# A change to a kernel

A Trainium2 kernel in raw Bass. Each change is traced through the code before it is run; then its result is given, and at the end why.

## The inputs

From the reference program:

~~~python
D_MODEL = 1024
BATCH = 1
SEQ = 1024
DEPTH = 1
DEC_BATCH = 8
DEC_SEQ = 1
PAST_LEN = 8192
PAGE_SIZE = 128
LRU_W = D_MODEL
LRU_HEADS = 16
LRU_BLOCK = LRU_W // LRU_HEADS
LRU_C = 8.0
CONV_W = 4
SSD_INNER = D_MODEL
SSD_HEADS = 16
SSD_HEAD_DIM = SSD_INNER // SSD_HEADS
SSD_GROUPS = 2
SSD_STATE = 128
SSD_CHUNK = 128
SSD_CONV_DIM = SSD_INNER + 2 * SSD_GROUPS * SSD_STATE
MIX_W = LRU_W + SSD_INNER
IN_COLS = 2 * LRU_W + SSD_INNER + SSD_CONV_DIM + SSD_HEADS
SPLITS = (LRU_W, 2 * LRU_W, 2 * LRU_W + SSD_INNER, 2 * LRU_W + SSD_INNER + SSD_CONV_DIM)
N_EXPERT_GROUPS = 4
EXPERTS_PER_GROUP = 8
N_EXPERTS = N_EXPERT_GROUPS * EXPERTS_PER_GROUP
TOP_K = 2
D_FF_EXPERT = D_MODEL // 2
MOE_BLOCK = 128
N_MOD = 6
LN_EPS = 1e-5
RMS_EPS = 1e-6
kernel_name = 'hymba_rglru_ssd_hmoe_step'
~~~

The reference program's inputs, by name, type and shape:

~~~text
x_prompt: float32 [1, 1024, 1024]
x_sample: float32 [8, 1, 1024]
c_prompt: float32 [1, 1024]
c_sample: float32 [8, 1024]
state_lru_conv: float32 [1, 8, 3, 1024]
state_lru_h: float32 [1, 8, 1024]
state_ssd_conv: float32 [1, 8, 3, 1536]
state_ssd: float32 [1, 8, 16, 64, 128]
w_ada: float32 [1, 1024, 6144]
b_ada: float32 [1, 6144]
w_in: float32 [1, 1024, 4624]
lru_conv_w: float32 [1, 4, 1024]
lru_conv_b: float32 [1, 1024]
lru_wa: float32 [1, 16, 64, 64]
lru_ba: float32 [1, 16, 64]
lru_wx: float32 [1, 16, 64, 64]
lru_bx: float32 [1, 16, 64]
lru_lambda: float32 [1, 1024]
lru_norm_g: float32 [1, 1024]
ssd_conv_w: float32 [1, 4, 1536]
ssd_conv_b: float32 [1, 1536]
ssd_dt_bias: float32 [1, 16]
ssd_a_log: float32 [1, 16]
ssd_d: float32 [1, 16]
ssd_norm_g: float32 [1, 1024]
w_out: float32 [1, 2048, 1024]
ln1_g: float32 [1, 1024]
ln1_b: float32 [1, 1024]
w_rg: float32 [1, 1024, 4]
b_rg: float32 [1, 4]
w_re: float32 [1, 1024, 32]
b_re: float32 [1, 32]
w_gate: float32 [1, 32, 1024, 512]
w_up: float32 [1, 32, 1024, 512]
w_down: float32 [1, 32, 512, 1024]
ln2_g: float32 [1, 1024]
ln2_b: float32 [1, 1024]
~~~

## The kernel

This version passes the check below. Parts that the changes do not touch are left out, as marked.

~~~python
from contextlib import ExitStack
import numpy as np
import concourse.bass as bass
from concourse import mybir
F32 = mybir.dt.float32
F32R = mybir.dt.float32r
I32 = mybir.dt.int32
U32 = mybir.dt.uint32
ALU = mybir.AluOpType
ACT = mybir.ActivationFunctionType
AX = mybir.AxisListType
P = 128
# ... lines 13 to 25 left out
NE = 32
# ... lines 27 to 29 left out
CAP = 32
NOV = 64
# ... lines 32 to 42 left out
    def __init__(self, eng, sem, base=0):
        self.eng, self.sem, self.base, self.n = eng, sem, base, 0
# ... lines 45 to 48 left out
def build_step(nc, x_prompt, x_sample, c_prompt, c_sample, state_lru_conv, state_lru_h, state_ssd_conv,
# ... lines 50 to 59 left out
    with ctx:
        NTT = NT + 1
        NBLK = NE + NOV + 8
        NO_TOKEN = 4096
        QW = P // CAP
        DQ = D // QW
# ... lines 66 to 81 left out
        qidx = sb("qidx", [P, NBLK])
# ... lines 83 to 186 left out
        itmp = at(47400, NBLK).bitcast(I32)
# ... lines 188 to 190 left out
        def sem(name):
            s = nc.alloc_semaphore(name)
            in_first.append(s)
            return s
# ... lines 195 to 308 left out
        vector_once = sem("vector_once")
# ... lines 310 to 320 left out
        with nc.Block() as block:
            @block.sync
            def _(sp):
                sp.dma_start(cin[0:1, :], c_prompt).then_inc(c_loaded, 16)
                sp.dma_start(cin[1:9, :], c_sample).then_inc(c_loaded, 16)
                def load_w(col, b):
                    sp.dma_start(wsl[b], win_t[:, :, bass.ds(col, P)]).then_inc(w_loaded[b], 16)
# ... lines 328 to 426 left out
            def _(gp):
# ... lines 428 to 461 left out
                gp.iota(itmp[:, 0:NBLK], pattern=[[1, NBLK]], base=0, channel_multiplier=0).then_inc(gc, 1)
                gp.iota(tokid, pattern=[[QW * P, NTT]], base=0, channel_multiplier=QW).then_inc(gc, 1)
                step.n += 2
                gp.wait_ge(gc, step.n)
                step(gp.tensor_scalar(tokv[:, :], tokid, -float(QW * NO_TOKEN), None, ALU.add))
# ... lines 467 to 469 left out
                step(gp.tensor_scalar(tokS[:, 1, :], tokv[:, :], float(QW * (SEQ + DEC)), None, ALU.add))
                step(gp.affine_select(out=tokS[:, 1, :], in_=tokS[:, 1, :], compare_op=ALU.is_ge, fill=0.0,
                                      base=SEQ + DEC - 1, pattern=[[-P, NTT]], channel_multiplier=-1))
                gp.tensor_scalar(desc[:, :], itmp[:, 0:EG], -1.0, float(EG), ALU.mult, ALU.add).then_inc(gpsimd_once, 1)
# ... lines 474 to 478 left out
                with gp.Fori(0, 4) as i:
                    for b in range(2):
                        gp.wait_ge(xo_ready[b], i + 1)
                        gp.dma_start(x_d[bass.ds(i * 2 + b, 1), :, :].rearrange("a p t -> (a p) t"),
                                     xo[b]).then_inc(xo_stored[b], 16)
                        gp.wait_ge(xo_stored[b], i * 16 + 16)
                        gp.sem_inc(pool_gate, 1)
# ... lines 486 to 567 left out
            def _(act):
# ... lines 569 to 589 left out
                def conv_tile(b, r, t):
# ... lines 591 to 603 left out
                    act.activation(cso[:, bass.ds(t + KT, 1), 0:3].rearrange("p a k -> p (a k)"),
                                   xb2[b][:, SEQ:SEQ + 3], ACT.Copy).then_inc(al, 1)
                    act.activation(cso[:, bass.ds(t + KT, 1), 3:27].rearrange("p a (r k) -> p (a r) k", k=3),
# ... lines 607 to 955 left out
            def _(ve):
# ... lines 957 to 1060 left out
                def conv_tile(b, r, t, out):
                    ve.tensor_copy(cur2[b][:, :], PT2[:, bass.ds(t, 1), :].rearrange("p a c -> p (a c)"))\
# ... lines 1063 to 1090 left out
                with ve.Fori(0, 2) as i:
                    for b in range(2):
                        w_low(b, i + 5)
                        conv_tile(b, i + 4, i * 2 + (8 + b),
                                  BC[:, bass.ds(i * 2 + b, 1), :].rearrange("p a t -> p (a t)"))
# ... lines 1096 to 1254 left out
        nc.clear_and_free_semaphores(in_first)
        nc.all_engine_barrier()
        first.close()
        sb("second_place", [P, 18432 + 11520])
        rs = [sb(f"rs{b}", [P, 2]) for b in range(2)]
        sel = sb("sel", [P, 2, DEC])
        wr = sb("wr", [P, KT, 36])
        brb = sb("brb", [P, 36])
        Lg = sb("Lg", [P, NTT, 36])
        gat = sb("gat", [P, 2, NTT])
        gsm = sb("gsm", [P, 12, NTT])
        rowidx = sb("rowidx", [P, P])
        slot_step = sb("slot_step", [P, NE])
        down_step = sb("down_step", [P, NE])
        fixed = sb("fixed", [P, NE])
        rank_at = sb("rank_at", [P, NE])
        lane = sb("lane", [P, 2])
        lane_int = sb("lane_int", [P, 2], I32)
        unit_of = sb("unit_of", [P, 4])
        icur = [sb(f"icur{b}", [P, 1], I32) for b in range(2)]
        scur = [sb(f"scur{b}", [P, 1], I32) for b in range(2)]
        mv2 = [sb(f"mv2{b}", [P, 2]) for b in range(2)]
        sd2 = [sb(f"sd2{b}", [P, 2]) for b in range(2)]
        def at2(off, *dims, parts=P):
            return at(off, *dims, parts=parts, base=arena2)
        def at4(off, *dims, parts=P):
            return at(off, *dims, parts=parts, base=big_end)
        ySs = at4(3072, 2 * KT, 32)
        ysum = at4(4096, 2, P)
        rowint = at4(4480, P).bitcast(I32)
        V, vT, O = at2(0, D), at2(1024, KT, P), at2(2048, D)
        R0 = 3072
        gate1, ln1g, ln1b, sc2, sh2 = [at2(R0 + 1024 * i, D) for i in range(5)]
        X = [at2(8192 + 1024 * b, D) for b in range(2)]
        dpart = at4(3584, 512)
        ysD4 = at2(11264, 2, 2, 32)
        ysDq = at2(11392, 2 * KT, DEC)
        gtmp = [at2(R0 + 2048 + NE * NTT * i, NTT, NE) for i in range(7)]
        gon = at(10240, 4 * NTT, EG, base=arena2).rearrange("p (a t) e -> p a t e", a=4)
        cnt = at2(10528, 6, NE)
        key, picked, here_units, here, columns, starts = [at2(11264 + NE * i, NE, parts=NE) for i in range(6)]
        inrow = at2(0, 2 * NTT, P)
        intok = at2(R0, 2 * NTT, NBLK)
# ... lines 1298 to 1303 stand in the diff
        hT, hth, h1 = [at2(5888 + 128 * i, 2, 2 * CAP) for i in range(3)]
        yo = [at2(6272 + DQ * b, DQ) for b in range(2)]
        xT = at2(6784, 2, P)
        xg = [at2(9040 + DQ * b, DQ) for b in range(2)]
        idxT, idxS = [at2(9552 + NBLK * i, NBLK).bitcast(I32) for i in range(2)]
        ctl = at2(9552 + 2 * NBLK, 4 * NBLK + 3 * NE + 1).bitcast(I32)
        def at5(off, *dims, parts=P):
            return at(off, *dims, parts=parts, base=ring)
        RING = 4
        xf = [at2(7040, D), at2(10496, D)] + [at5(GU_AT[1] + D * i, D) for i in range(7)]
        gate2 = at5(GU_AT[1] + 7 * D, D)
        ln2g, ln2b, gate2d = [at5(DN_AT[1] + D * i, D) for i in range(3)]
        dg = [[at5(DN_AT[1] + 3 * D + 256 * s + 128 * a, P) for a in range(2)] for s in range(RING)]
        f12 = [[at5(GU_AT[2] + 2048 * s + 1024 * a, D) for a in range(2)] for s in range(RING)]
        def sem(name):
            return ctx.enter_context(nc.semaphore("late_" + name))
        pool_gate = sem("pool_gate")
        gc = sem("gpsimd_step")
        icur_ready = sem("icur_ready")
        eT_mm = sem("eT_mm")
        xT_ready = sem("xT_ready")
        hb_ready = sem("hb_ready")
        hth_ready = sem("hth_ready")
        h1_ready = sem("h1_ready")
        hT_mm = sem("hT_mm")
        hT_ready = sem("hT_ready")
        yo_ready = sem("yo_ready")
        scur_ready = sem("scur_ready")
        rows2n_loaded = sem("rows2n_loaded")
        diag_ready = sem("diag_ready")
        fsum_mm = sem("fsum_mm")
        fsum_read = sem("fsum_read")
        fin_ready = sem("fin_ready")
        half_scaled = sem("half_scaled")
        halves_summed = sem("halves_summed")
        fsq_ready = sem("fsq_ready")
        fvar_ready = sem("fvar_ready")
        fstd_ready = sem("fstd_ready")
        frec_ready = sem("frec_ready")
# ... lines 1343 to 1349 stand in the diff
        up_copied = sem("up_copied")
        down_copied = sem("down_copied")
        gu_mm = sem("gu_mm")
        down_mm = sem("down_mm")
        xg_loaded = [sem(f"xg_loaded{b}") for b in range(2)]
        yo_stored = [sem(f"yo_stored{b}") for b in range(2)]
        f_loaded = [sem(f"f_loaded{s}") for s in range(RING)]
        xf_loaded = [sem(f"xf_loaded{t}") for t in range(NTT)]
        gate2d_loaded = sem("gate2d_loaded")
        y_stored = sem("y_stored")
        fl = sem("row_tile_step")
        wh_ready = sem("wh_ready")
        wl_ready = sem("wl_ready")
        yh_ready = sem("yh_ready")
        yl_ready = sem("yl_ready")
        ysq_ready = sem("ysq_ready")
        ysum_ready = sem("ysum_ready")
        rows1_loaded = sem("rows1_loaded")
        drow_loaded = sem("drow_loaded")
        ysd_zeroed = sem("ysd_zeroed")
        ysdh_ready = sem("ysdh_ready")
        ysdq_ready = sem("ysdq_ready")
        ysds_ready = sem("ysds_ready")
        sel_made = sem("sel_made")
        xr_used = sem("xr_used")
        pa_mm = sem("pa_mm")
        pb_mm = sem("pb_mm")
        ssq_mm = sem("ssq_mm")
        rsq_ready = sem("rsq_ready")
        rs_ready = sem("rs_ready")
        pa_read = sem("pa_read")
        pb_read = sem("pb_read")
        lst_ready = sem("lst_ready")
        lnv_ready = sem("lnv_ready")
        lns_ready = sem("lns_ready")
        xp1_ready = sem("xp1_ready")
        v_ready = sem("v_ready")
        wr_loaded = sem("wr_loaded")
        vt_mm = sem("vt_mm")
        vT_ready = sem("vT_ready")
        lg_mm = sem("lg_mm")
        y_loaded = [sem(f"y_loaded{b}") for b in range(3)]
        xr_loaded = [sem(f"xr_loaded{b}") for b in range(2)]
        xp1_stored = [sem(f"xp1_stored{b}") for b in range(2)]
# ... lines 1394 to 1397 left out
        (RANK_MM, UNITS_MM, START_MM, TOKT_MM, CTL_MM, TOKS_MM) = \
            (1, 2, 3, 4, 5, 6)
        vector_once = sem("vector_once")
        (RSEL_READY, A_READY, RANK_READY, HERE_READY, START_READY, APART_READY, UNIT_READY, IDX_READY, CTL_READY,
         IDXS_READY) = (2, 4, 5, 6, 7, 8, 9, 10, 11, 12)
# ... lines 1403 to 1407 left out
        CTL_E = 4 * NBLK
# ... lines 1409 to 1423 left out
        with nc.Block() as block:
            @block.sync
            def _(sp):
# ... lines 1427 to 1430 left out
                    sp.dma_start(yraw[h % 3], y_d[s * KT:(s + 1) * KT, :, t * P:(t + 1) * P].rearrange("k p t -> p k t"))\
                        .then_inc(y_loaded[h % 3], 16)
                def load_x(q):
                    if q >= 2:
                        sp.wait_ge(v_ready, q - 1)
                        sp.wait_ge(xp1_stored[q % 2], 16 * (q // 2))
                    if q == QD:
                        sp.dma_start(X[q % 2][0:DEC, :], x_sample[:, 0, :]).then_inc(xr_loaded[q % 2], 16)
                    else:
                        sp.dma_start(X[q % 2], x_prompt[0, first_row(q):first_row(q) + P, :]).then_inc(xr_loaded[q % 2], 16)
                wo_t = w_out[0].rearrange("(s k p) n -> s p k n", s=2, p=P)
                sp.sem_inc(y_loaded[0], 16)
                sp.sem_inc(y_loaded[2], 16)
                sp.wait_ge(y_last, 16)
                load_half(1)
                for h in range(2):
                    sp.dma_start(wo_raw[:, 8192 + 4096 * h:12288 + 4096 * h].rearrange("p (k n) -> p k n", k=4),
                                 wo_t[0][:, 4 * h:4 * h + 4, :]).then_inc(wo_loaded[2 + h], 16)
                for dst, src in ((gate1, mod_d[0:1, 2 * D:3 * D]), (ln1g, ln1_g), (ln1b, ln1_b),
                                 (sc2, mod_d[0:1, 4 * D:5 * D]), (sh2, mod_d[0:1, 3 * D:4 * D])):
                    sp.dma_start(dst, src.to_broadcast([P, D])).then_inc(rows1_loaded, 16)
                    if dst is gate1:
                        load_x(0)
                load_x(1)
                for dst, src in ((wr[:, :, 0:NG], w_rg[0]), (wr[:, :, NG:NG + NE], w_re[0])):
                    sp.dma_start(dst, src.rearrange("(k p) n -> p k n", p=P)).then_inc(wr_loaded, 16)
                sp.dma_start(brb[:, 0:NG], b_rg.to_broadcast([P, NG])).then_inc(wr_loaded, 16)
                sp.dma_start(brb[:, NG:NG + NE], b_re.to_broadcast([P, NE])).then_inc(wr_loaded, 16)
                for q in range(NTT - 1):
                    if q + 1 != QD:
                        for h in (2 * ORDER[q + 1], 2 * ORDER[q + 1] + 1):
                            if h >= 3:
                                load_half(h)
                    if q + 1 >= 2:
                        load_x(q + 1)
                def expert_at(x):
                    if x < FIRST:
                        return x
                    return sp.value_load(ctl[0:1, CTL_O + x:CTL_O + x + 1], min_val=0, max_val=NE - 1)
                def load_gate_up(x, e):
                    s, w = ((x - 1) % 3, GU_AT[(x - 1) % 3]) if x else (3, 0)
                    for i, src in enumerate((w_gate, w_up)):
# ... lines 1473 to 1480 stand in the diff
                    return sp.value_load(ctl[0:1, CTL_E + x - 1:CTL_E + x], min_val=2, max_val=NBLK)
                def copied_gate_up(x):
                    return sp.value_load(ctl[0:1, CTL_G + x - 1:CTL_G + x], min_val=2 * QW, max_val=QW * NBLK)
                sp.wait_ge(pa_mm, NTT)
                load_gate_up(0, expert_at(0))
                sp.wait_ge(pb_mm, NTT)
                load_down(0, expert_at(0))
                for x in (1, 2):
                    load_gate_up(x, expert_at(x))
# ... lines 1490 to 1517 stand in the diff
                for t in range(NT):
                    sp.dma_start(xf[t], xp1_d[t * P:(t + 1) * P, :]).then_inc(xf_loaded[t], 16)
                sp.dma_start(gate2, mod_d[0:1, 5 * D:6 * D].to_broadcast([P, D])).then_inc(rows2n_loaded, 16)
                sp.dma_start(xf[NT][0:DEC, :], xp1_d[SEQ:SEQ + DEC, :]).then_inc(xf_loaded[NT], 16)
                sp.wait_ge(down_copied, copied_down(NE - 2))
                for dst, src in ((ln2g, ln2_g), (ln2b, ln2_b)):
                    sp.dma_start(dst, src.to_broadcast([P, D])).then_inc(rows2n_loaded, 16)
                sp.dma_start(gate2d[0:DEC, :], mod_d[1:9, 5 * D:6 * D]).then_inc(gate2d_loaded, 16)
                pairs = sp.value_load(ctl[0:1, CTL_N:CTL_N + 1], min_val=NE // 2 - 1, max_val=(NE + NOV) // 2 - 1)
                def load_f(t, rows):
                    for a in range(2):
                        row = a * (SEQ + DEC) + t * P
                        sp.dma_start(f12[t % RING][a][0:rows, :], f_d[row:row + rows, :])\
                            .then_inc(f_loaded[t % RING], 16)
                for b in range(2):
                    sp.wait_ge(yo_stored[b], pairs * 16 + 16)
                for t in range(RING):
                    load_f(t, P)
                for t in range(NTT):
                    if t + RING < NTT:
                        sp.wait_ge(fin_ready, t + 1)
                        load_f(t + RING, P if t + RING < NT else DEC)
                    if t > 0:
                        sp.wait_ge(y_ready, t)
                        sp.dma_start(y_prompt[0, (t - 1) * P:t * P, :], xf[t - 1]).then_inc(y_stored, 16)
                sp.wait_ge(y_ready, NTT)
                sp.dma_start(y_sample[:, 0, :], xf[NT][0:DEC, :]).then_inc(y_stored, 16)
                sp.wait_ge(y_stored, 16 * NTT)
                sp.wait_ge(out_stored, 16 * 7)
            @block.gpsimd
            def _(gp):
                step = Chain(gp, gc)
                step(gp.iota(rowint, pattern=[[0, QW], [1, CAP]], base=0, channel_multiplier=0))
                step(gp.tensor_copy(rowidx[:, :], rowint))
                step(gp.iota(lane_int[:, 0:1], pattern=[[1, 1]], base=0, channel_multiplier=1))
                step(gp.memset(lane[:, 1:2], float(QW * NO_TOKEN)))
                for i in range(1, QW):
                    step(gp.memset(lane[CAP * i:CAP * i + CAP, 1:2], float(QW * NO_TOKEN + i)))
                for e in range(3):
# ... lines 1557 to 1562 stand in the diff
                middle = rank_at[:, FIRST:FIRST + EVERY * NBIG].rearrange("p (i j) -> p i j", i=NBIG)
                step(gp.iota(big_at, pattern=[[-1, NBIG]], base=FIRST + NBIG - 1, channel_multiplier=0))
                step(gp.iota(small_at, pattern=[[EVERY - 1, NBIG], [1, EVERY - 1]], base=FIRST + NBIG, channel_multiplier=0))
                step(gp.tensor_copy(rank_at[:, :], eidx[:, :]))
                step(gp.tensor_copy(middle[:, :, 0], big_at))
                step(gp.tensor_copy(middle[:, :, 1:EVERY], small_at))
                step(gp.tensor_scalar(fixed[:, :], eidx[:, :], -1.0, float(NE - 1), ALU.mult, ALU.add))
                for e in range(FIRST - 1):
                    step(gp.memset(fixed[:, e:e + 1], 2.0 ** 17 * (FIRST - e)))
                gp.memset(fixed[:, FIRST - 1:FIRST], 2.0 ** 17).then_inc(gpsimd_once, 1)
                gp.memset(ySs, 0.0).then_inc(ysd_zeroed, 1)
                gp.memset(ysD4, 0.0).then_inc(ysd_zeroed, 1)
                gp.tensor_tensor(sel[:, :, :], ident[:, 0:64].rearrange("p (n r) -> p n r", n=2)[:, :, 0:DEC],
                                 ident[:, 64:128].rearrange("p (n r) -> p n r", n=2)[:, :, 0:DEC], ALU.add).then_inc(sel_made, 1)
                for q in range(NTT):
                    r = rows_of(q)
                    gp.wait_ge(xp1_ready, q + 1)
                    gp.dma_start(xp1_d[first_row(q):first_row(q) + r, :], X[q % 2][0:r, :]).then_inc(xp1_stored[q % 2], 16)
                    if q == QD - 1:
                        gp.dma_start(O[0:DEC, :], mod_d[1:9, 2 * D:3 * D]).then_inc(drow_loaded, 16)
                    if q == QD:
                        gp.dma_start(O[0:DEC, :], mod_d[1:9, 3 * D:4 * D]).then_inc(drow_loaded, 16)
                    gp.wait_ge(v_ready, q + 1)
                    gp.dma_start(v_d[first_row(q):first_row(q) + r, :], V[0:r, :]).then_inc(v_stored, 16)
                    if q == QD - 1:
                        gp.wait_ge(v_stored, 16 * QD)
                        gp.wait_ge(vt_mm, QD)
                        gp.dma_start(V[0:DEC, :], mod_d[1:9, 4 * D:5 * D]).then_inc(drow_loaded, 16)
                gp.wait_ge(xp1_stored[0], 16 * 5)
                gp.wait_ge(xp1_stored[1], 16 * 4)
                step(gp.memset(xg[0], 0.0))
                gp.memset(xg[1], 0.0).then_inc(gpsimd_once, 1)
                gp.wait_ge(vector_once, A_READY)
                for a in range(2):
                    gp.affine_select(out=gtmp[a], in_=gtmp[a], compare_op=ALU.is_ge, fill=0.0, base=SEQ + DEC - 1,
                                     pattern=[[-P, NTT], [0, NE]], channel_multiplier=-1).then_inc(gpsimd_once, 1)
                gp.wait_ge(vector_once, APART_READY)
                gp.tensor_tensor(inblk, inblk, tokS[:, :, :].rearrange("p a t -> p (a t)").unsqueeze(2)
                                 .to_broadcast([P, 2 * NTT, NBLK]), ALU.mult).then_inc(gpsimd_once, 1)
                gp.wait_ge(gpsimd_once, XG_ZEROED)
                gp.wait_ge(vector_once, IDX_READY)
                gp.wait_ge(v_stored, 16 * NTT)
                v_q = v_d.rearrange("t (q n) -> (t q) n", q=QW)
                f_q = f_d.rearrange("t (q n) -> (t q) n", q=QW)
                def gather(u, b):
                    gp.wait_ge(icur_ready, u + 1)
                    gp.sem_inc(pool_gate, 1)
                    gp.indirect_dma_start(xg[b], None, v_q, bass.IndirectOffsetOnAxis(ap=icur[b][:, :], axis=0),
                                          bounds_check=QW * (SEQ + DEC) - 1, oob_is_err=False)\
                        .then_inc(xg_loaded[b], 16)
                def scatter(u, b):
                    gp.wait_ge(yo_ready, u + 1)
                    gp.wait_ge(scur_ready, u + 1)
                    gp.sem_inc(pool_gate, 1)
                    gp.indirect_dma_start(f_q, bass.IndirectOffsetOnAxis(ap=scur[b][:, :], axis=0), yo[b], None,
                                          bounds_check=QW * 2 * (SEQ + DEC) - 1, oob_is_err=False)\
# ... lines 1619 to 1621 left out
                gp.wait_ge(vector_once, IDXS_READY)
                pairs = gp.value_load(ctl[0:1, CTL_N:CTL_N + 1], min_val=NE // 2 - 1, max_val=(NE + NOV) // 2 - 1)
# ... lines 1624 to 1633 left out
            def _(act):
# ... lines 1635 to 1675 left out
                act.sem_inc(yh_ready, 1)
                act.sem_inc(ysq_ready, 1)
                act.sem_inc(wh_ready, WH0)
# ... lines 1679 to 1708 left out
                    if q + 1 < NTT and q + 1 != QD:
                        h = 2 * ORDER[q + 1]
                        y_high(h)
                        y_square(h)
                        if q == QD + 1:
                            norm_root(q - 1, 1)
                            pa_out(q)
                        y_square(h + 1)
                    if q not in (QD, QD + 1):
                        v_out(q - 1)
                    if q == 1:
                        act.wait_ge(ysd_zeroed, 2)
                        act.activation(ySs[:, :, 0:DEC], yS[:, :, :], ACT.Copy).then_inc(ysdh_ready, 1)
                        act.activation(ysDq, yS[:, :, :], ACT.Square).then_inc(ysdq_ready, 1)
                norm_root(NTT - 1, 0)
                norm_root(NTT - 1, 1)
                v_out(NTT - 1)
                act.wait_ge(vector_once, RSEL_READY)
                act.activation(gon[:, 3, :, 0:NG], gon[:, 3, :, 0:NG], ACT.Exp).then_inc(scalar_once, 1)
                act.activation(gsm[:, 4, :], gsm[:, 4, :], ACT.Exp).then_inc(scalar_once, 1)
                half = PS[:, 4, 0:2 * P].rearrange("p (c m r) -> p c m r", c=2, m=2)
                def hb_out(u):
                    act.wait_ge(gu_mm, u * QW + QW)
                    act.wait_ge(hT_mm, u)
                    act.activation(hb, PS[:, 3, 0:FH], ACT.Copy).then_inc(hb_ready, 1)
                def half_tanh(u):
                    act.wait_ge(hT_mm, u + 1)
                    act.wait_ge(h1_ready, u)
                    act.activation(hth, half[:, :, 0, :], ACT.Tanh, scale=0.5).then_inc(hth_ready, 1)
                def y_out(u, j, b):
                    act.wait_ge(down_mm, u + 1)
                    act.wait_ge(yo_stored[b], j * 16)
                    act.activation(yo[b], PS[:, 6, 0:DQ], ACT.Copy).then_inc(yo_ready, 1)
                ahead = [act.alloc_register(f"gate_{n}") for n in ("new", "here", "at")]
                def gate_look(u):
                    act.reg_mov(ahead[0], act.value_load(ctl[0:1, bass.ds(u, 1)], min_val=0, max_val=1))
                    act.reg_mov(ahead[1], act.value_load(ctl[0:1, bass.ds(u + NBLK, 1)], min_val=1, max_val=NE))
                    act.reg_mov(ahead[2], act.value_load(ctl[0:1, bass.ds(u + 2 * NBLK, 1)], min_val=GU_AT[0],
                                                         max_val=GU_AT[2]))
                def gate_copy(before):
                    new = act.snap(ahead[0], min_val=0, max_val=1)
                    with act.If(new > 0):
                        here = act.snap(ahead[1], min_val=1, max_val=NE)
# ... lines 1752 to 1781 stand in the diff
                hb_out(pairs * 2 + 1)
                y_out(pairs * 2, pairs, 0)
                half_tanh(pairs * 2 + 1)
                def diagonals(t):
                    for a in range(2):
                        act.activation(dg[t % RING][a], ident[:, :], ACT.Copy, scale=gat[:, a, t:t + 1])\
                            .then_inc(diag_ready, 1)
                for t in range(1, RING):
                    diagonals(t)
                y_out(pairs * 2 + 1, pairs, 1)
                act.wait_ge(f_loaded[0], 32)
                act.activation(f12[0][0], f12[0][0], ACT.Copy, scale=gat[:, 0, 0:1]).then_inc(half_scaled, 1)
                for t in range(NTT):
                    q = slice(0, P if t < NT else DEC)
                    if t == 0:
                        act.wait_ge(halves_summed, 1)
                        diagonals(RING)
                    elif t + RING < NTT:
                        act.wait_ge(fsum_mm, t)
                        diagonals(t + RING)
                    act.wait_ge(fvar_ready, t + 1)
                    act.activation(PS[q, 6:8, :], xf[t][q, :].rearrange("p (a n) -> p a n", a=2), ACT.Square,
                                   bias=mv2[t % 2][q, 1:2], accum_out=sd2[t % 2][q, 1:2]).then_inc(fsq_ready, 1)
                    act.wait_ge(fsq_ready, t + 1)
                    act.activation(sd2[t % 2][q, 0:1], sd2[t % 2][q, 1:2], ACT.Sqrt, scale=1.0 / D, bias=eps[q, :])\
                        .then_inc(fstd_ready, 1)
            @block.tensor
            def _(pe):
                def out_slab(q, h, k):
                    s = 1 - h % 2
                    i, bank = (k if s == SSD else KT + k), 2 * (h % 2)
                    if q == 0:
                        pe.wait_ge(wh_ready, i + 1)
                        pe.wait_ge(wl_ready, i + 1)
                    for a, b in PARTS:
                        for n in range(2):
                            mm = pe.matmul(PS[:, bank + n, :], (yh[h % 2], yl3[h % 3])[a][:, k, :],
                                           (WH, WL)[b][i][:, 512 * n:512 * n + 512],
                                           start=(k == 0 and (a, b) == PARTS[0]),
                                           stop=(k == KT - 1 and (a, b) == PARTS[-1]))
                    return mm
                def square_sums(q):
# ... lines 1824 to 1909 left out
                for n in range(2 * NTT):
                    mm = pe.matmul(PS[:, 2, 0:NBLK], inrow[:, n, :], intok[:, n, :], start=(n == 0), stop=(n == 2 * NTT - 1))
# ... lines 1912 to 1917 left out
                for n in range(2 * NTT):
                    mm = pe.matmul(PS[:, 7, 0:NBLK], inrow[:, n, :], inblk[:, n, :], start=(n == 0), stop=(n == 2 * NTT - 1))
# ... lines 1920 to 1926 left out
                def gate_up(u):
                    pe.wait_ge(xT_ready, u + 1)
                    pe.wait_ge(hb_ready, u)
                    for q in range(QW):
                        pe.wait_ge(gate_copied, u * QW + (q + 1))
                        pe.wait_ge(up_copied, u * QW + (q + 1))
                        for c in range(2):
                            for g in range(4):
                                w = 4096 * (g // 2) + 1024 * q + 512 * c + FH * (g % 2)
                                mm = pe.matmul(PS[32 * g:32 * g + 32, 3, 0:FH], xT[:, c, CAP * q:CAP * q + CAP],
                                               wcur[:, w:w + FH], start=(q == 0 and c == 0),
                                               stop=(q == QW - 1 and c == 1))
# ... lines 1939 to 1956 left out
                pairs = pe.value_load(ctl[0:1, CTL_N:CTL_N + 1], min_val=NE // 2 - 1, max_val=(NE + NOV) // 2 - 1)
# ... lines 1958 to 1992 left out
            def _(ve):
# ... lines 1994 to 2065 left out
                ve.sem_inc(yl_ready, 1)
                ve.sem_inc(wl_ready, WH0)
# ... lines 2068 to 2175 left out
                step(ve.scalar_tensor_tensor(out=bend, in0=eidx[:, :], scalar=float(CAP), in1=bend,
# ... lines 2177 to 2192 left out
                ve.wait_ge(xp1_stored[0], 16 * 5)
                ve.wait_ge(xp1_stored[1], 16 * 4)
                ve.wait_ge(v_stored, 16 * NTT)
                step(ve.scalar_tensor_tensor(out=inblk, in0=qidx[:, :].unsqueeze(1).to_broadcast([P, 2 * NTT, NBLK]),
                                             scalar=float(CAP), in1=start_of.unsqueeze(2).to_broadcast([P, 2 * NTT, NBLK]),
                                             op0=ALU.mult, op1=ALU.is_equal))
                step(ve.tensor_tensor(intok.rearrange("p (a t) q -> p a t q", a=2),
                                      inblk.rearrange("p (a t) q -> p a t q", a=2), tokv[:, :].unsqueeze(1).unsqueeze(3).to_broadcast([P, 2, NTT, NBLK]),
# ... lines 2201 to 2207 left out
                step(ve.tensor_scalar(ctl[0:1, CTL_N:CTL_N + 1], n_e[0:1, 0:1], -ROUND / CAP, None, ALU.add))
                step(ve.tensor_scalar(bend[:, NE - 1:NE], bend[:, NE - 1:NE], float(NBLK), None, ALU.add))
# ... lines 2210 to 2212 left out
                step(ve.tensor_tensor(n_e, spare, down_step[:, :], ALU.mult))
# ... lines 2214 to 2219 left out
                ve.tensor_scalar(idxT[:, :], PS[:, 2, 0:NBLK], lane[:, 1:2], None, ALU.add).then_inc(vector_once, 1)
# ... lines 2221 to 2223 left out
                step(ve.tensor_scalar(ctl[0:1, CTL_E:CTL_G], bend[0:1, :], 1.0, None, ALU.add))
                step(ve.tensor_scalar(ctl[0:1, CTL_G:CTL_N], bend[0:1, :], float(QW), float(QW), ALU.mult, ALU.add))
                step(ve.tensor_copy(ctl[0:1, CTL_O:CTL_O + NE], PS[0:1, 6, 0:NE]))
                ve.wait_ge(tensor_once, CTL_MM)
                step(ve.tensor_copy(ctl[0:1, 0:NBLK], PS[0:1, 5, 0:NBLK]))
                step(ve.tensor_scalar(ctl[0:1, NBLK:2 * NBLK], PS[0:1, 5, P:P + NBLK], 1.0, None, ALU.add))
                step(ve.tensor_scalar(ctl[0:1, 2 * NBLK:3 * NBLK], PS[0:1, 5, 2 * P:2 * P + NBLK], float(GU_AT[2]), None, ALU.add))
                ve.tensor_scalar(ctl[0:1, 3 * NBLK:4 * NBLK], PS[0:1, 5, 3 * P:3 * P + NBLK], float(DN_AT[1]), None, ALU.add)\
                    .then_inc(vector_once, 1)
                half = PS[:, 4, 0:2 * P].rearrange("p (c m r) -> p c m r", c=2, m=2)
                def x_out(u):
                    ve.wait_ge(eT_mm, u + 1)
                    ve.wait_ge(gu_mm, u * QW)
                    ve.tensor_copy(xT, PS[:, 0, 0:2 * P].rearrange("p (c t) -> p c t", c=2)).then_inc(xT_ready, 1)
                def h_out(u):
                    ve.wait_ge(hth_ready, u + 1)
                    ve.scalar_tensor_tensor(out=h1, in0=hth, scalar=1.0, in1=half[:, :, 0, :], op0=ALU.add, op1=ALU.mult)\
                        .then_inc(h1_ready, 1)
                    ve.wait_ge(h1_ready, u + 1)
                    ve.wait_ge(down_mm, u)
                    ve.scalar_tensor_tensor(out=hT, in0=h1, scalar=0.5, in1=half[:, :, 1, :], op0=ALU.mult, op1=ALU.mult)\
                        .then_inc(hT_ready, 1)
                def gather_rows(u, b):
                    ve.tensor_copy(icur[b][:, :], idxT[:, bass.ds(u, 1)]).then_inc(icur_ready, 1)
                def scatter_rows(u, j, b):
                    ve.wait_ge(yo_stored[b], j * 16)
                    ve.tensor_copy(scur[b][:, :], idxS[:, bass.ds(u, 1)]).then_inc(scur_ready, 1)
                ahead = [ve.alloc_register(f"up_{n}") for n in ("new", "here", "at")]
                behind = [ve.alloc_register(f"down_{n}") for n in ("new", "here")]
                def up_look(u):
                    for r, a in zip(behind, ahead):
                        ve.reg_mov(r, a)
                    up_look_first(u)
                def up_look_first(u):
                    ve.reg_mov(ahead[0], ve.value_load(ctl[0:1, bass.ds(u, 1)], min_val=0, max_val=1))
                    ve.reg_mov(ahead[1], ve.value_load(ctl[0:1, bass.ds(u + NBLK, 1)], min_val=1, max_val=NE))
                    ve.reg_mov(ahead[2], ve.value_load(ctl[0:1, bass.ds(u + 2 * NBLK, 1)], min_val=GU_AT[0],
                                                       max_val=GU_AT[2]))
                def up_copy(u, before):
                    new = ve.snap(ahead[0], min_val=0, max_val=1)
                    with ve.If(new > 0):
                        here = ve.snap(ahead[1], min_val=1, max_val=NE)
                        w = ve.snap(ahead[2], min_val=GU_AT[0], max_val=GU_AT[2])
                        ve.wait_ge(gu_here, here)
                        for q in range(QW):
                            if q == 2:
                                x_out(u)
                            ve.wait_ge(gu_mm, before * QW + (q + 1))
                            ve.tensor_copy(wcur[:, 4096 + 1024 * q:5120 + 1024 * q],
                                           ring[:, bass.ds(w + (4096 + 1024 * q), 1024)]).then_inc(up_copied, 1)
                    with ve.If(new < 1):
                        ve.sem_inc(up_copied, QW)
                        x_out(u)
                def down_copy(u):
# ... lines 2278 to 2284 stand in the diff
                    with ve.If(new < 1):
                        ve.sem_inc(down_copied, 1)
                ve.wait_ge(gu_here, 1)
                ve.sem_inc(up_copied, QW)
                ve.wait_ge(dn_here, 1)
                ve.sem_inc(down_copied, 1)
                x_out(0)
                gather_rows(2, 0)
                ve.wait_ge(tensor_once, TOKS_MM)
                ve.tensor_scalar(idxS[:, :], PS[:, 7, 0:NBLK], lane[:, 1:2], None, ALU.add).then_inc(vector_once, 1)
                up_look_first(1)
                up_copy(1, 0)
                gather_rows(3, 1)
                up_look(2)
                ve.wait_ge(vector_once, IDXS_READY)
                for u in range(2):
                    h_out(u)
                    up_copy(u + 2, u + 1)
                    gather_rows(u + 4, u)
                    scatter_rows(u, 0, u)
                    down_copy(u + 1)
                    up_look(u + 3)
                ve.wait_ge(vector_once, CTL_READY)
                pairs = ve.value_load(ctl[0:1, CTL_N:CTL_N + 1], min_val=NE // 2 - 1, max_val=(NE + NOV) // 2 - 1)
                with ve.Fori(1, pairs) as j:
                    for b in range(2):
                        h_out(j * 2 + b)
                        up_copy(j * 2 + (b + 2), j * 2 + (b + 1))
                        gather_rows(j * 2 + (b + 4), b)
                        scatter_rows(j * 2 + b, j, b)
                        down_copy(j * 2 + (b + 1))
                        up_look(j * 2 + (b + 3))
                h_out(pairs * 2)
                scatter_rows(pairs * 2, pairs, 0)
                down_copy(pairs * 2 + 1)
                h_out(pairs * 2 + 1)
                scatter_rows(pairs * 2 + 1, pairs, 1)
                ve.wait_ge(rows2n_loaded, 48)
                def combine(t, rows):
                    q, s, d = slice(0, rows), t % RING, t % 2
                    part = f12[s][0][q, :]
                    x = xf[t][q, :]
                    gate = (gate2 if t < NT else gate2d)[q, :]
# ... lines 2328 to 2390 left out
~~~

## The check

Each version is built for the chip and then run in the instruction-level simulator with its race detector on. The run must end, and the outputs must be finite and agree with the reference within bounds. A version can fail by a data race, a semaphore race, a deadlock, NaN or inf, wrong values, a read of memory that it has not written, or a refusal by the build. The simulator fills memory that was never written with NaN and refuses most reads of bytes that still belong to an earlier tile. The race detector takes semaphore waits and drains, with what follows from them, as order. Queue order serves between TensorE's matmuls and transposes, except in the row-tile case below; on another engine it does not order a compute instruction's write after an earlier compute instruction's read, whatever the distance. It also counts as data races, when nothing orders them, two engines on one PSUM bank and 32-partition quadrant, reads included; two matmuls from different row tiles of one tiling mode into one bank and quadrant; and two Pool instructions in which different Q7 cores both read or both write the same 16 partitions, the cores being counted from each operand's start partition. A wait on an engine's compute instruction covers its earlier compute instructions. Most reads of SBUF or PSUM bytes last written under another tensor's name are refused, padding included.

## Change 1, to the kernel above

~~~diff
--- before.py
+++ after.py
@@ -1298,6 +1298,7 @@
         inblk = at2(7168, 2 * NTT, NBLK)
         GU, DN = 2 * KT * FF, KT * FF
         GU_AT, DN_AT = [12288, 20480, 36864], [28672, 32768]
+        LATE_DN = [GU_AT[(NE - 5) % 3], GU_AT[(NE - 5) % 3] + 4096]
         wcur = ring[:, 0:GU + DN]
         FH = FF // 2
         hb = at2(5632, FH)
@@ -1343,7 +1344,7 @@
         fc_ready = sem("fc_ready")
         y_ready = sem("y_ready")
         gu_loaded = [sem(f"gu_loaded{s}") for s in range(4)]
-        dn_loaded = [sem(f"dn_loaded{s}") for s in range(3)]
+        dn_loaded = [sem(f"dn_loaded{s}") for s in range(5)]
         gu_here = sem("gu_here")
         dn_here = sem("dn_here")
         gate_copied = sem("gate_copied")
@@ -1473,8 +1474,14 @@
                         sp.dma_start(ring[:, w + 4096 * i:w + 4096 * i + 4096].rearrange("p (q f) -> p q f", q=QW),
                                      src[0, bass.ds(e, 1)].rearrange("a (q p c) f -> p (a q) (c f)", q=QW, p=P))\
                             .then_inc(gu_loaded[s], 16)
+                def down_place(x):
+                    if x == 0:
+                        return 2, GU
+                    if x >= NE - 2:
+                        return x - NE + 5, LATE_DN[x - NE + 2]
+                    return (x - 1) % 2, DN_AT[(x - 1) % 2]
                 def load_down(x, e):
-                    s, w = ((x - 1) % 2, DN_AT[(x - 1) % 2]) if x else (2, GU)
+                    s, w = down_place(x)
                     sp.dma_start(ring[:, w:w + DN].rearrange("p (c n) -> p c n", c=FF // P),
                                  w_down[0, bass.ds(e, 1)].rearrange("a (c p) n -> p (a c) n", p=P)).then_inc(dn_loaded[s], 16)
                 def copied_down(x):
@@ -1490,28 +1497,46 @@
                     load_down(x, expert_at(x))
                 sp.wait_ge(gu_loaded[3], 32)
                 sp.sem_inc(gu_here, 1)
-                for x in range(NE):
-                    if x + 1 < NE:
-                        sp.wait_ge(gu_loaded[x % 3], 32 * ((x + 3) // 3))
-                        sp.sem_inc(gu_here, 1)
-                    sp.wait_ge(dn_loaded[(x - 1) % 2 if x else 2], 16 * ((x + 1) // 2 if x else 1))
+                def gate_up_here(x):
+                    sp.wait_ge(gu_loaded[(x - 1) % 3], 32 * ((x + 2) // 3))
+                    sp.sem_inc(gu_here, 1)
+                def down_here(x):
+                    sp.wait_ge(dn_loaded[down_place(x)[0]], 16 * ((x + 1) // 2 if 0 < x < NE - 2 else 1))
                     sp.sem_inc(dn_here, 1)
-                    if x >= 2 and x + 1 < NE:
+                def gate_up_when_copied(x, before):
+                    e = expert_at(x)
+                    chunks = copied_gate_up(before)
+                    sp.wait_ge(gate_copied, chunks)
+                    sp.wait_ge(up_copied, chunks)
+                    load_gate_up(x, e)
+                gate_up_here(1)
+                down_here(0)
+                sp.wait_ge(vector_once, IDXS_READY)
+                sp.wait_ge(tensor_once, TOKS_MM)
+                for b, n in ((0, 5), (1, 4)):
+                    sp.wait_ge(xp1_stored[b], 16 * n)
+                load_gate_up(3, expert_at(3))
+                gate_up_here(2)
+                down_here(1)
+                gate_up_when_copied(4, 1)
+                for x in range(2, NE):
+                    if x + 1 < NE - 2:
                         e = expert_at(x + 1)
                         sp.wait_ge(down_copied, copied_down(x - 1))
                         load_down(x + 1, e)
-                    if x == 0:
-                        sp.wait_ge(vector_once, IDXS_READY)
-                        sp.wait_ge(tensor_once, TOKS_MM)
-                        for b, n in ((0, 5), (1, 4)):
-                            sp.wait_ge(xp1_stored[b], 16 * n)
-                        load_gate_up(3, expert_at(3))
-                    if x >= 1 and x + 3 < NE:
-                        e = expert_at(x + 3)
-                        chunks = copied_gate_up(x)
+                    if x + 1 == NE - 2:
+                        e = expert_at(x + 1)
+                        chunks = copied_gate_up(NE - 4)
                         sp.wait_ge(gate_copied, chunks)
                         sp.wait_ge(up_copied, chunks)
-                        load_gate_up(x + 3, e)
+                        load_down(x + 1, e)
+                    down_here(x)
+                    if x + 1 < NE:
+                        gate_up_here(x + 1)
+                    if 5 <= x + 2 < NE:
+                        gate_up_when_copied(x + 2, x - 1)
+                    if x + 2 == NE - 1:
+                        load_down(x + 2, expert_at(x + 2))
                 chunks = copied_gate_up(NE - 3)
                 sp.wait_ge(gate_copied, chunks)
                 sp.wait_ge(up_copied, chunks)
@@ -1557,6 +1582,8 @@
                     step(gp.memset(slot_step[:, e::3], float(GU_AT[e % 3] - GU_AT[(e + 2) % 3])))
                 for e in range(2):
                     step(gp.memset(down_step[:, e::2], float(DN_AT[e % 2] - DN_AT[(e + 1) % 2])))
+                step(gp.memset(down_step[:, NE - 3:NE - 2], float(LATE_DN[0] - DN_AT[(NE - 4) % 2])))
+                step(gp.memset(down_step[:, NE - 2:NE - 1], float(LATE_DN[1] - LATE_DN[0])))
                 gp.tensor_copy(lane[:, 0:1], lane_int[:, 0:1]).then_inc(gpsimd_once, 1)
                 big_at = rowint[:, 0:NBIG]
                 small_at = rowint[:, 32:32 + (EVERY - 1) * NBIG].rearrange("p (i j) -> p i j", i=NBIG)
@@ -1752,30 +1779,30 @@
                         w = act.snap(ahead[2], min_val=GU_AT[0], max_val=GU_AT[2])
                         act.wait_ge(gu_here, here)
                         for q in range(QW):
+                            if q == 2:
+                                hb_out(before)
                             act.wait_ge(gu_mm, before * QW + (q + 1))
                             act.activation(wcur[:, 1024 * q:1024 * q + 1024], ring[:, bass.ds(w + 1024 * q, 1024)],
                                            ACT.Copy).then_inc(gate_copied, 1)
                     with act.If(new < 1):
                         act.sem_inc(gate_copied, QW)
+                        hb_out(before)
                 act.wait_ge(vector_once, CTL_READY)
                 pairs = act.value_load(ctl[0:1, CTL_N:CTL_N + 1], min_val=NE // 2 - 1, max_val=(NE + NOV) // 2 - 1)
                 act.wait_ge(gu_here, 1)
                 act.sem_inc(gate_copied, QW)
                 gate_look(1)
                 gate_copy(0)
-                hb_out(0)
                 gate_look(2)
                 for u in range(2):
                     half_tanh(u)
                     gate_copy(u + 1)
-                    hb_out(u + 1)
                     gate_look(u + 3)
                     y_out(u, 0, u)
                 with act.Fori(1, pairs) as j:
                     for b in range(2):
                         half_tanh(j * 2 + b)
                         gate_copy(j * 2 + (b + 1))
-                        hb_out(j * 2 + (b + 1))
                         gate_look(j * 2 + (b + 3))
                         y_out(j * 2 + b, j, b)
                 half_tanh(pairs * 2)
@@ -2278,7 +2305,7 @@
                     new = ve.snap(behind[0], min_val=0, max_val=1)
                     with ve.If(new > 0):
                         here = ve.snap(behind[1], min_val=1, max_val=NE)
-                        w = ve.value_load(ctl[0:1, bass.ds(u + 3 * NBLK, 1)], min_val=DN_AT[0], max_val=DN_AT[1])
+                        w = ve.value_load(ctl[0:1, bass.ds(u + 3 * NBLK, 1)], min_val=min(DN_AT + LATE_DN), max_val=max(DN_AT + LATE_DN))
                         ve.wait_ge(dn_here, here)
                         ve.wait_ge(down_mm, u)
                         ve.tensor_copy(wcur[:, GU:GU + DN], ring[:, bass.ds(w, DN)]).then_inc(down_copied, 1)
~~~

### Trace

1. Hunks in order.
- `LATE_DN`: two down-weight places inside a gate/up slot of `ring`.
- `dn_loaded`: three semaphores become five.
- `down_place`, `load_down`: experts NE-2 and NE-1 go to `LATE_DN` with semaphores 3 and 4.
- SP loop: rewritten order of loads, of `gu_here` and `dn_here` increments, and of the waits on copies.
- Pool: two more memsets into `down_step`, columns 29 and 30.
- ScalarE: `hb_out(before)` moves inside `gate_copy`, to q == 2 or into the new < 1 branch.
- VectorE: the bounds of `w` in `down_copy` widen.

2. Addresses. KT = 8 and FF = 512, so GU = 8192 and DN = 4096 elements of `ring`. `GU_AT` gives slot 0 [12288, 20480), slot 1 [20480, 28672) and slot 2 [36864, 45056). `DN_AT` gives [28672, 32768) and [32768, 36864). With NE = 32, (NE - 5) % 3 = 27 % 3 = 0, so `LATE_DN` = [12288, 16384]. Expert 30's down weights take [12288, 16384) and expert 31's take [16384, 20480). Together they fill gate/up slot 0.

3. Semaphores of `down_place`. x = 0 gives 2, x = 30 gives 30 - 32 + 5 = 3, and x = 31 gives 4. All lie in range(5). `down_here(30)` and `down_here(31)` wait for 16, which one DMA gives. For x = 29 the semaphore is 28 % 2 = 0 and the target is 16 * 15 = 240; odd experts 1 to 29 are fifteen loads, so it agrees. For x = 28 it is semaphore 1 with 16 * 14, and even experts 2 to 28 are fourteen. These counts close.

4. `down_step`. Column e is the move from expert e to e + 1, as in `DN_AT[e % 2] - DN_AT[(e + 1) % 2]`. Column 29 becomes 12288 - DN_AT[28 % 2] = 12288 - 28672; expert 29 sits at DN_AT[0] = 28672, so the sum lands on 12288. Column 30 adds 4096 and lands on 16384. The new memsets are chained and come before the `gpsimd_once` increment on `lane`. The bounds of `w`, 12288 to 32768, cover all values, and w + 4096 stays inside the ring.

5. Could the SP order stop before the end? Prologue: `gate_up_here(1)` and `down_here(0)` give `gu_here` 2 and `dn_here` 1. Expert 3 is loaded, `gate_up_here(2)` and `down_here(1)` give 3 and 2, and then expert 4 waits on expert 1's copies. At x = 2, `load_down(3)` waits for expert 1's down copy. VectorE reaches `down_copy(v)` after `up_copy(v + 1)`, which may need expert 2, hence `gu_here` 3: already given. A middle trip, x = 15, waits for the down copy of expert 14. The preceding `up_copy` needs at most expert 15, whose `gate_up_here(15)` ran at x = 14. The same distance holds throughout, so no cycle appears here. At x = 3, expert 5 is loaded after expert 2's copies and goes to slot 1, which expert 2 used; that is correct reuse.

6. `hb_out` inside `gate_copy`. For block `before` it waits `gu_mm >= before*QW + 4` and `hT_mm >= before`. Does PE need the later chunks of `gate_copied` to reach these? Block `before` uses chunks already counted for it, while q = 2 and 3 belong to block before + 1, whose `gate_up` waits for `hb_ready >= before + 1` anyway. Every old pair, `gate_copy(0)`/`hb_out(0)` and `gate_copy(u + 1)`/`hb_out(u + 1)`, has before equal to the old argument, and both branches call it once. The last `hb_out(pairs * 2 + 1)` stays separate. The increments agree. PE's transposes between these points are in lines left out.

7. Who else uses slot 0 late? `load_gate_up` picks `(x - 1) % 3`. Expert 28 gives 27 % 3 = 0, expert 29 gives 1, expert 30 gives 2, and expert 31 gives 30 % 3 = 0. So is slot 0 really free after expert 28? Expert 31's gate and up weights are bound for [12288, 20480) too.

8. Trip x = 29 by hand. `x + 1 < NE - 2` is 30 < 30, false. `x + 1 == NE - 2` is true: SP waits for `copied_gate_up(28)` and issues `load_down(30)` into [12288, 16384) with `dn_loaded[3]`. `down_here(29)` waits on `dn_loaded[0]`. `gate_up_here(30)` waits on `gu_loaded[2]`. Then `5 <= 31 < 32` holds, so `gate_up_when_copied(31, 28)` waits for expert 28's chunks, which are already reached, and issues `load_gate_up(31)`. Its gate DMA (i = 0) writes [12288, 16384) and its up DMA (i = 1) writes [16384, 20480).
Then `x + 2 == NE - 1` holds and `load_down(31, ...)` writes [16384, 20480) without any wait.

9. Does anything order `load_down(30)` before expert 31's gate DMA? No wait before it shows that the first has landed: `dn_loaded[3] >= 16` would show it, and that wait is in `down_here(30)`, at x = 30. Both DMAs leave on the SP queue. The Trainium skill's DMA page says that completion is not FIFO per issuing engine, and that only a wait on the first DMA's completion semaphore orders a dependent one. The two writes therefore overlap on the same 4096 elements of 128 partitions, unordered. The up DMA and `load_down(31)` form a second such pair: `gate_up_here(31)` comes only at x = 30.

10. Can routing avoid this? The expert number from `expert_at` changes only the source; destinations follow from the Python index x, and these DMAs stand outside any conditional. Every run issues them. Even if the writes landed in some order, expert 30's down weights and expert 31's gate weights cannot both survive, so values would also be wrong, as a later consequence.

11. The tail: `xf[2]` to `xf[8]` and `gate2` use slot 1 after `copied_gate_up(NE - 3)`, `f12` uses slot 2, and neither touches slot 0. They add nothing ahead of the finding.

12. Weighing: indices, counts, down steps and the moved `hb_out` hold as far as the printed lines show. The slot chosen for `LATE_DN` is that of expert 28, and expert 31 shares it. The forecast is a data race between SP's DMAs into `ring` at x = 29, met on every schedule; wrong values would follow only if the race were not reported.

Verdict before the run: it fails with a data race (chance of passing: 3 in 100).

### Result

The version failed with a semaphore race.

~~~text
SemaphoreRace: Activation (I-8583) increments semaphore 142:late_gate_copied from 8 to 12 and is not ordered after PE (I-10318)'s wait for it >= 7, which can be met by Activation (I-8485) (incremented it to 7) and also by this update: on hardware the wait may pass after either.
~~~

## Trying a fix

PE's wait for `late_gate_copied` >= 7 is `gate_up(1)` at q == 2. Activation I-8485, chunk 2 of `gate_copy(0)`, counts to 7; I-8583 is the `sem_inc` of `gate_copy(1)`, 8 to 12. That increment does not wait for earlier activations to complete. Previously `hb_out(0)` followed all four chunks, so the `hT_mm` wait in `half_tanh(0)` covered them through `hb_ready`. Moved to q == 2, it covers only chunks 0 and 1. The new < 1 branch must first wait for its own earlier count, `before * QW + QW`; this keeps the early `hb_out`. The collision of steps 8 to 10 remains behind it: `LATE_DN` needs expert 29's slot, after its copies, with the `xf` loads held until expert 31's down copy.

~~~diff
--- before.py
+++ after.py
@@ -1299,5 +1299,5 @@
         GU, DN = 2 * KT * FF, KT * FF
         GU_AT, DN_AT = [12288, 20480, 36864], [28672, 32768]
-        LATE_DN = [GU_AT[(NE - 5) % 3], GU_AT[(NE - 5) % 3] + 4096]
+        LATE_DN = [GU_AT[(NE - 4) % 3], GU_AT[(NE - 4) % 3] + 4096]
         wcur = ring[:, 0:GU + DN]
         FH = FF // 2
@@ -1525,10 +1525,4 @@
                         sp.wait_ge(down_copied, copied_down(x - 1))
                         load_down(x + 1, e)
-                    if x + 1 == NE - 2:
-                        e = expert_at(x + 1)
-                        chunks = copied_gate_up(NE - 4)
-                        sp.wait_ge(gate_copied, chunks)
-                        sp.wait_ge(up_copied, chunks)
-                        load_down(x + 1, e)
                     down_here(x)
                     if x + 1 < NE:
@@ -1537,5 +1531,10 @@
                         gate_up_when_copied(x + 2, x - 1)
                     if x + 2 == NE - 1:
-                        load_down(x + 2, expert_at(x + 2))
+                        chunks = copied_gate_up(x)
+                        sp.wait_ge(gate_copied, chunks)
+                        sp.wait_ge(up_copied, chunks)
+                        for n in (x + 1, x + 2):
+                            load_down(n, expert_at(n))
+                sp.wait_ge(down_copied, copied_down(NE - 1))
                 chunks = copied_gate_up(NE - 3)
                 sp.wait_ge(gate_copied, chunks)
@@ -1786,4 +1785,5 @@
                                            ACT.Copy).then_inc(gate_copied, 1)
                     with act.If(new < 1):
+                        act.wait_ge(gate_copied, before * QW + QW)
                         act.sem_inc(gate_copied, QW)
                         hb_out(before)
~~~

The own-count wait puts every bulk increment after the chunks that PE counted; its target was already issued, so it cannot block. Expert 31's gate and up weights now have slot 0 alone. Slot 1 takes the two late down loads after expert 29's copies, with `gu_here` and `dn_here` already given, then `xf` and `gate2` after expert 31's down copy. The down steps become -8192 and 4096. The remaining risk is left-out PE order and control arithmetic; passing is likely. Chance of passing: 80 in 100.

The patched version passed the check.

The run confirms the patch as a whole; it was not run on a chip. The own-count wait cures the reported race. The late down loads now wait for expert 29's copies, not 28's. Holding `xf[0]` and `xf[1]` too is more than slot 1 needs. The cause's "covered them through `hb_ready`" rests on left-out PE lines, so it is only likely.

## Why change 1 failed

The deciding rule is that an increment which a wait did not count, but which could stand in for one that it counted, must be ordered after that wait or after the increments that it counted. A bare `sem_inc` behind activations that its engine has not waited for gets neither from queue position. Before the change the late `hb_out` likely supplied the second order (PE's lines between are not printed): by the check's rule a wait on a compute instruction covers its engine's earlier compute ones.

The second fault, which no run showed, has its own rule. Two DMAs that write the same bytes need an order between them, such as a wait on the first one's completion semaphore, and two sets of weights needed together cannot share a slot.

The first fault could also give wrong values on a chip. The Trainium skill's PSUM page says that a sequencer instruction waits only for earlier ones to be dispatched. With the value at 6, adding 4 gives 10, which passes PE's waits for 7 and 8 while `wcur` is still being copied (not run).

The trace in hindsight. Step 6 stopped short. It matched the calls of `hb_out` and the count of increments ("The increments agree") and asked only whether PE could deadlock. It never asked what ScalarE's `act.sem_inc(gate_copied, QW)` had waited for. VectorE has a similar shape in `up_copy`, with `x_out(u)` at q == 2, but there `h_out` waits on its own `h1_ready` before the next `up_copy`.

Steps 8 and 9 stand by the code: `load_down(30)` and `load_gate_up(31)` both write from 12288, and `load_down(31)` overlaps the up weights; in neither pair does a wait on the first DMA's semaphore come between. No run showed this collision. The patched version removes it by placing `LATE_DN` in slot 1 after expert 29's copies.
Step 11 was right that the tail leaves slot 0 alone, but `xf[2]` to `xf[8]` and `gate2` lie in slot 1, so the patched version has to hold them until expert 31's down copy.

Step 12 made that race the forecast and carried step 6's omission into a false claim by counting the moved `hb_out` among what holds. The forecast race arises only at x = 29, while the reported one arises at block 1's waits.

To carry over. When an instruction whose completion another engine answers is moved ahead of copies that increment a semaphore, check that the issuing engine's next bare `sem_inc` on that semaphore is still ordered after those copies, or after the waits that count them.
